# A change to a kernel

A Trainium2 kernel in raw Bass. Each change is traced through the code before it is run; then its result is given, and at the end why.

## The inputs

From the reference program:

~~~python
D_MODEL = 1024
BATCH = 1
SEQ = 256
DEPTH = 2
DEC_BATCH = 8
DEC_SEQ = 1
PAST_LEN = 2048
PAGE_SIZE = 128
N_LAYERS_A = (DEPTH + 1) // 2
N_LAYERS_B = DEPTH // 2
DN_HEADS = 8
DN_DK = 128
DN_DV = 128
DN_QK_W = DN_HEADS * DN_DK
DN_V_W = DN_HEADS * DN_DV
CONV_WIDTH = 4
CONV_CH = 2 * DN_QK_W + DN_V_W
CHUNK = 64
POOL_WINDOWS = (2, 4, 8, 16)
POOL_GROUPS = len(POOL_WINDOWS)
POOL_W = D_MODEL
POOL_GW = POOL_W // POOL_GROUPS
POOL_BUF = max(POOL_WINDOWS) - 1
N_MEM = 256
X_HEADS = 4
X_DH = 128
X_W = X_HEADS * X_DH
D_FF = 2816
N_EXPERTS = 8
TOP_K = 2
D_FF_EXPERT = 3584
A_IN_W = CONV_CH + DN_V_W + 2 * DN_HEADS + X_W
A_MIX_W = DN_V_W + X_W
B_IN_W = POOL_W + X_W
B_MIX_W = POOL_W + X_W
EPS = 1e-6
kernel_name = "hybrid_deltanet_pool_memxattn_decode_step"
_drawn_inputs = setup_inputs
def setup_inputs(seed: int = 0) -> dict:
    key = jax.random.key(seed)
    ks = iter(jax.random.split(key, 40))
    def nrm(shape, scale):
        return jax.random.normal(next(ks), shape, jnp.float32) * scale
    def gain(shape):
        return 1.0 + nrm(shape, 0.1)
    na, nb = N_LAYERS_A, N_LAYERS_B
    return {
        'x_prompt': nrm((BATCH, SEQ, D_MODEL), 1.0),
        'x_sample': nrm((DEC_BATCH, DEC_SEQ, D_MODEL), 1.0),
        'state_dn': nrm((na, DEC_BATCH, DN_HEADS, DN_DK, DN_DV), 0.1),
        'state_dn_conv': nrm((na, DEC_BATCH, CONV_WIDTH - 1, CONV_CH), 1.0),
        'state_pool': nrm((nb, DEC_BATCH, POOL_BUF, POOL_W), 1.0),
        'cache_mem_k': nrm((DEPTH, DEC_BATCH, N_MEM, X_HEADS, X_DH), 1.0),
        'cache_mem_v': nrm((DEPTH, DEC_BATCH, N_MEM, X_HEADS, X_DH), 1.0),
        'mem_prompt': nrm((BATCH, N_MEM, D_MODEL), 1.0),
        'a_norm1': gain((na, D_MODEL)),
        'a_w_in': nrm((na, D_MODEL, A_IN_W), D_MODEL ** -0.5),
        'a_conv_w': nrm((na, CONV_WIDTH, CONV_CH), CONV_WIDTH ** -0.5),
        'a_a_log': jnp.log(jax.random.uniform(next(ks), (na, DN_HEADS), jnp.float32, 1.0, 16.0)),
        'a_dt_bias': -4.0 + nrm((na, DN_HEADS), 0.5),
        'a_o_norm': gain((na, DN_DV)),
        'a_w_out': nrm((na, A_MIX_W, D_MODEL), A_MIX_W ** -0.5),
        'a_norm2': gain((na, D_MODEL)),
        'a_ffn_wi': nrm((na, D_MODEL, 2 * D_FF), D_MODEL ** -0.5),
        'a_ffn_wo': nrm((na, D_FF, D_MODEL), D_FF ** -0.5),
        'b_norm1': gain((nb, D_MODEL)),
        'b_w_in': nrm((nb, D_MODEL, B_IN_W), D_MODEL ** -0.5),
        'b_pool_w': nrm((nb, POOL_GROUPS, POOL_GW, POOL_GW), POOL_GW ** -0.5),
        'b_pool_scale': gain((nb, POOL_W)),
        'b_w_out': nrm((nb, B_MIX_W, D_MODEL), B_MIX_W ** -0.5),
        'b_norm2': gain((nb, D_MODEL)),
        'b_router': nrm((nb, D_MODEL, N_EXPERTS), D_MODEL ** -0.5),
        'b_moe_wi': nrm((nb, N_EXPERTS, D_MODEL, 2 * D_FF_EXPERT), D_MODEL ** -0.5),
        'b_moe_wo': nrm((nb, N_EXPERTS, D_FF_EXPERT, D_MODEL), D_FF_EXPERT ** -0.5),
        'm_norm': gain((DEPTH, D_MODEL)),
        'm_w_k': nrm((DEPTH, D_MODEL, X_W), D_MODEL ** -0.5),
        'm_w_v': nrm((DEPTH, D_MODEL, X_W), D_MODEL ** -0.5),
        'final_norm': gain((D_MODEL,)),
    }
def setup_inputs(seed=0):
    import zlib
    import numpy as np
    out = dict(_drawn_inputs(seed))
    spreads = {}
    factors = {}
    for name, (base, spread) in spreads.items():
        noise = np.random.default_rng([zlib.crc32(name.encode()), seed]).standard_normal(out[name].shape)
        drawn = base * np.exp(spread * noise) if base else spread * noise
        out[name] = __import__('jax').numpy.asarray(drawn.astype(out[name].dtype))
    for name, factor in factors.items():
        out[name] = (out[name] * factor).astype(out[name].dtype)
    return out
~~~

## The kernel

This version passes the check below. Parts that the changes do not touch are left out, as marked.

~~~python
from contextlib import ExitStack
import numpy as np
import concourse.bass as bass
from concourse import mybir
F32 = mybir.dt.float32
F32R = mybir.dt.float32r
I32 = mybir.dt.int32
ALU = mybir.AluOpType
ACT = mybir.ActivationFunctionType
AX = mybir.AxisListType.X
P = 128
D = 1024
KD = D // P
SEQ, NS = 256, 8
# ... lines 15 to 29 left out
E = 8
FE = 3584
KE = FE // P
SG, SL = 3, 32
C = SG * SL
ROUNDS = -(-T // C)
# ... lines 36 to 97 left out
CIOTA = CUNIT + 32
CTIE = CIOTA + P
CINV = CTIE + E * E
CN = CINV + 4 * 16
# ... lines 102 to 107 left out
def build(nc, ins, outs):
    ctx = ExitStack()
    with ctx:
# ... lines 111 to 114 left out
        consts = sb("consts", CN)
# ... lines 116 to 132 left out
        PP = [ctx.enter_context(nc.psum_tensor(f"PP{i}", [P, 1024], F32)) for i in range(4)]
        def bank(b):
            return PP[b // 2][:, (b % 2) * 512:(b % 2) * 512 + 512]
        ident = consts[:, CIDENT:CIDENT + P]
        tri = consts[:, CTRI:CTRI + P]
        stri = consts[:, CSTRI:CSTRI + P]
        neg = consts[:, CNEG:CNEG + P]
        iota = consts[:, CIOTA:CIOTA + P]
        step32 = consts[:, CLVL:CLVL + (LV - 1) * 32].rearrange("p (l j) -> p l j", l=LV - 1)
        pair32 = consts[:, CPAIR:CPAIR + 32]
        unit32 = consts[:, CUNIT:CUNIT + 32]
# ... lines 144 to 257 left out
        xtok = cut(gen, 0, 3 * D).rearrange("p (t c) -> p t c", t=3)
        xs = cut(gen, 10240, SG * KD * SL)
        yslot = cut(gen, 12288, D)
        disp = cut(gen, 13312, 3 * C)
        grow2 = cut(gen, 15424, D)
# ... lines 263 to 266 left out
        home = [cut(hbuf, 0, D), cut(hbuf, D, D), cut(gen, 14400, D)]
# ... lines 268 to 280 left out
        posx = cut(gen, 6360, 3)
# ... lines 282 to 293 left out
        rows = nc.dram_tensor("slot_rows", ((NST + 1) * C, D), F32).ap()
        step_rows = rows.rearrange("(a p) n -> a p n", p=C)
# ... lines 296 to 306 left out
        tsum, troot, tinv = asum[:, 0:6], amx[:, 0:3], ars[:, 0:3]
# ... lines 308 to 314 left out
        def s(name):
            if name not in names:
                names[name] = sem(name)
            return names[name]
# ... lines 319 to 340 left out
        def dense_low(v, n):
            v.wait_ge(s("d_hi"), TURN[n] + 1)
            high, low = halves(n)
            v.tensor_tensor(low, draw[n % DRAW][:, 0:WIDTH[DENSE[n][0]]], high.bitcast(F32), ALU.subtract)\
# ... lines 345 to 356 left out
        def quad(b):
            return slice(32 * b, 32 * b + 32)
# ... lines 359 to 363 left out
        def _(sp):
# ... lines 365 to 368 left out
            for n, (kind, i) in enumerate(DENSE):
                if n == 1:
                    sp.dma_start(memT, ins["mem"].rearrange("p (k t) -> p k t", k=KD)).then_inc(s("memory_loaded"), 16)
                if n == 2:
                    sp.dma_start(hbuf[:, :], ins["x"]).then_inc(s("x_loaded"), 16)
                    sp.dma_start(consts[:, :], ins["consts"]).then_inc(s("consts_loaded"), 16)
                    sp.dma_start(router[:, :], ins["router"]).then_inc(s("consts_loaded"), 16)
                    sp.dma_start(wba[:, :], ins["wba"]).then_inc(s("consts_loaded"), 16)
# ... lines 377 to 400 left out
                if (kind, i) == ("a_out", 0):
                    for x in range(4):
                        sp.wait_ge(s("ain_mm"), 34 if x < 2 else 36)
                        sl = slice(x * DCH, (x + 1) * DCH)
# ... lines 405 to 443 left out
            sp.dma_start(grow2, ins["grow2"]).then_inc(s("consts_loaded"), 16)
# ... lines 445 to 456 left out
            sp.wait_ge(s("xt_tok"), 3)
            sp.dma_start(gfin, ins["gfin"]).then_inc(s("consts_loaded"), 16)
# ... lines 459 to 482 left out
        def _(pool):
# ... lines 484 to 501 left out
            for i in range(NST + 1):
# ... lines 503 to 506 left out
                if i == 1:
                    pool.wait_ge(s("gsum_stored"), 16)
                    for c in range(NCH):
                        pool.dma_start(grows[c], decay_rows[c * H:(c + 1) * H].rearrange("(a x) t -> a (x t)", a=1).to_broadcast([P, H * P]))\
                            .then_inc(s("grows_loaded"), 16)
                pool.dma_start(step_rows[i].rearrange("p (j n) -> p j n", j=4), zrow[0:C].unsqueeze(1).to_broadcast([C, 4, 256]))\
# ... lines 513 to 576 left out
            def sample_values(r):
                pool.tensor_tensor(ublk[r].rearrange("p (n c) -> p n c", c=P), urow.unsqueeze(1).to_broadcast([P, 4, P]),
                                   own16[:, 4 * r:4 * r + 4].unsqueeze(2).to_broadcast([P, 4, P]), ALU.mult).then_inc(s("sd_in"), 1)
            sample_values(0)
            sample_values(1)
            faded(1)
            sample_values(2)
            sample_values(3)
            faded(4)
            faded(6)
            def sent(i):
                pool.wait_ge(s("state_new"), 4 * (i + 1))
                pool.dma_start(outs["state"][i], state[:, i * DCH:(i + 1) * DCH]).then_inc(s(f"state_stored{i // 2}"), 16)
            sent(0)
            faded(7)
            for i in range(1, 4):
                sent(i)
            pool.wait_ge(s("S_done"), 2)
            pool.dma_start(outs["S"], Sb).then_inc(s("kv_S_stored"), 16)
            pool.wait_ge(s("kv_S_stored"), 80)
            pool.memset(diag_b, 0.0).then_inc(s("diag_zero"), 1)
            pool.dma_start(poolbuf, ins["poolbuf"]).then_inc(s("poolbuf_loaded"), 16)
            pool.wait_ge(s("pool_state"), 2)
            store(outs["pool"], pst)
            pool.wait_ge(s("pm_mm"), KD)
# ... lines 602 to 608 stand in the diff
                for j in range(2):
                    pool.indirect_dma_start(rows, bass.IndirectOffsetOnAxis(place_i[0:n, 3 * j + t:3 * j + t + 1], 0),
                                            xtok[0:n, t, :], None).then_inc(s("rows_written"), 16)
            pool.wait_ge(s("y_out"), 1)
            pool.dma_start(step_rows[NST], yslot[0:C]).then_inc(s("y_stored"), 16)
            pool.wait_ge(s("steps_known"), 1)
            last_step = pool.value_load(nsteps_i[0:1, 1:2], min_val=E - 1, max_val=NST - 1)
            pool.wait_ge(s("rows_written"), 96)
            with pool.Fori(0, last_step) as st:
                pool.wait_ge(s("xs_ready"), st + 1)
                following = step_rows[bass.ds(st + 1, 1)].rearrange("a (s p) n -> p (a s) n", s=SG)
                for q in range(4):
                    pool.dma_start(xrow[SL * q:SL * (q + 1)].rearrange("p (s c) -> p s c", s=SG), following[:, :, 2 * P * q:2 * P * (q + 1)])\
                        .then_inc(s("xrow_loaded"), 16)
                pool.wait_ge(s("y_out"), st + 2)
                pool.dma_start(step_rows[bass.ds(st, 1)].rearrange("a p n -> p (a n)"), yslot[0:C]).then_inc(s("y_stored"), 16)
                pool.wait_ge(s("y_stored"), st * 16 + 32)
            pool.wait_ge(s("pos_mm"), 2)
            for j, dst in enumerate((y1, y2)):
                for t in range(3):
                    n = P if t < 2 else NS
                    pool.indirect_dma_start(dst[t][0:n, :], None, rows,
                                            bass.IndirectOffsetOnAxis(place_i[0:n, 3 * j + t:3 * j + t + 1], 0))\
                        .then_inc(s("rows_written" if j else f"y_back{t}"), 16)
        @block.scalar
        def _(a):
            own = [0]
            def link(ins_):
                own[0] += 1
                ins_.then_inc(s("act_own"), 1)
                a.wait_ge(s("act_own"), own[0])
# ... lines 640 to 661 left out
            for k in range(KD):
                a.activation(sqm[:, k * NM:(k + 1) * NM], memT[:, k, :], ACT.Square).then_inc(s("norm_sq"), 1)
# ... lines 664 to 670 left out
            for k in range(KD):
                a.activation(sq[:, k * T:(k + 1) * T], h[:, k, :], ACT.Square).then_inc(s("norm_sq"), 1)
# ... lines 673 to 839 left out
            parts = (slice(0, P), slice(P, T))
# ... lines 841 to 922 left out
            def residual_norm(i, last, b):
                for t in range(KD):
# ... lines 925 to 930 left out
                    a.activation(sq[:, t * T:(t + 1) * T], h[:, t, :], ACT.Square).then_inc(s("norm_sq"), 1)
# ... lines 932 to 963 left out
            sample_exp(1, bank(4))
            a.wait_ge(s("att_o"), 3)
            a.activation(cat_hb[:, H:H + XH, 0:SEQ], PP[0][:, :].rearrange("p (m c) -> p m c", m=XH), ACT.Copy).then_inc(s("m_hi"), 1)
            sample_weights(1, bank(5))
            dense_high(a, AT["b_out", 0])
            pool_high(0)
            pool_high(1)
            dense_high(a, AT["b_out", 1])
            sample_out(1, bank(4))
            a.wait_ge(s("att_o"), 4)
            a.activation(cat_hb[:, H:H + XH, SEQ:T], bank(5)[:, 0:P].rearrange("p (x r) -> p x r", r=32)[:, :, 0:NS], ACT.Copy)\
                .then_inc(s("m_hi"), 1)
            pool_high(2)
            pool_high(3)
            def token_square(t, part, src):
                n = P if t < 2 else NS
                return a.activation(sqx[t][part][0:n, :], (PP[t] if t < 2 else bank(5))[0:n, src], ACT.Square,
                                    accum_out=tsum[0:n, 3 * part + t:3 * part + t + 1])
            for t in range(KD - DSET):
                next_high(AT["b_out", t])
                if t == 4:
                    a.wait_ge(s("xt_mm"), 4)
                    a.wait_ge(s("zeroed"), 6)
                    token_square(2, 0, slice(0, 512))
                    a.activation(home[2][0:NS, 0:512], bank(5)[0:NS, :], ACT.Copy).then_inc(s("xt_out"), 1)
            for t in range(2):
                token_square(t, 0, slice(0, 512))
            a.activation(troot[:, 0:1], epsc[:, 0:1], ACT.Sqrt)
            a.wait_ge(s("xt_mm"), KD)
            for t in range(2):
                token_square(t, 1, slice(512, D))
            token_square(2, 1, slice(0, 512)).then_inc(s("norm_sq"), 1)
            a.activation(home[2][0:NS, 512:D], bank(5)[0:NS, :], ACT.Copy).then_inc(s("xt_out"), 1)
            a.wait_ge(s("norm_ss"), 5)
            a.activation(troot, tsum[:, 0:3], ACT.Sqrt, bias=epsc[:, 0:1], scale=1.0 / D).then_inc(s("norm_rt"), 1)
            for t in range(2):
                a.wait_ge(s("xt_tok"), t + 1)
                a.activation(home[t], PP[t][:, :], ACT.Copy).then_inc(s("xt_out"), 1)
            a.wait_ge(s("rt_sub"), 2)
            a.activation(rr[1], rr[1], ACT.Exp).then_inc(s("gate_exp"), 1)
            a.wait_ge(s("steps_known"), 1)
            last_step = a.value_load(nsteps_i[0:1, 1:2], min_val=E - 1, max_val=NST - 1)
            def expert(st, last):
                for b in range(2):
                    if b:
                        a.wait_ge(s("up_h"), st * (2 * SG) + SG)
                    a.wait_ge(s("w_used"), st * PERX + (16 * b + KD))
                    for g in range(SG):
                        a.activation(esil[g], bank(g)[:, 0:FQ], ACT.Silu).then_inc(s("up_sil"), 1)
                if last:
                    a.wait_ge(s("pos_mm"), 2)
                    a.activation(spread, PP[0][:, 0:3 * 2 * P], ACT.Copy).then_inc(s("xt_hi"), 1)
                    a.activation(yroot[:, 0:1], epsc[:, 0:1], ACT.Sqrt)
# ... lines 1017 to 1029 left out
        def _(v):
            own = [0]
            def link(ins_):
                own[0] += 1
                ins_.then_inc(s("dve_own"), 1)
                v.wait_ge(s("dve_own"), own[0])
            m_lo = [0]
            def low(dst, high_, src, n, k):
                m_lo[0] += 1
                v.wait_ge(s("m_hi"), m_lo[0])
                v.tensor_tensor(dst[:, k * n:(k + 1) * n], src[:, k, :], high_[:, k * n:(k + 1) * n].bitcast(F32), ALU.subtract)\
# ... lines 1041 to 1045 left out
            def add_squares(buf, i, n):
                for k in range(KD):
                    v.wait_ge(s("norm_sq"), i * KD + k + 1)
                    if k:
                        ins_ = v.tensor_tensor(buf[:, k * n:(k + 1) * n], buf[:, k * n:(k + 1) * n], buf[:, (k - 1) * n:k * n], ALU.add)
# ... lines 1051 to 1058 left out
            def memory_low(l):
                for k in range(KD):
# ... lines 1061 to 1063 left out
                    v.scalar_tensor_tensor(out=meml[l][:, k * NM:(k + 1) * NM], in0=memT[:, k, :], scalar=gains[:, g:g + 1],
                                           in1=memh[l][:, k * NM:(k + 1) * NM].bitcast(F32), op0=ALU.mult, op1=ALU.subtract)\
# ... lines 1066 to 1078 left out
            v.tensor_tensor(halves(0)[1][:, 0:DCH // 2], draw[0][:, 0:DCH // 2], halves(0)[0][:, 0:DCH // 2].bitcast(F32), ALU.subtract)\
                .then_inc(s("m_lo"), 1)
            v.wait_ge(s("d_hi"), 1)
            v.tensor_tensor(halves(0)[1][:, DCH // 2:DCH], draw[0][:, DCH // 2:DCH], halves(0)[0][:, DCH // 2:DCH].bitcast(F32),
                            ALU.subtract).then_inc(s("d_lo"), 1)
# ... lines 1084 to 1122 left out
            v.wait_ge(s("consts_loaded"), 48)
            v.reduce_sum(sel16, ident.rearrange("p (g c) -> p c g", g=4)[:, 0:16, :], AX).then_inc(s("zeroed"), 1)
            rk = router[:, :].rearrange("p (k c) -> p k c", k=KD)
            v.tensor_tensor(rk, rk, gains[:, GB2:GB2 + KD].unsqueeze(2).to_broadcast([P, KD, E]), ALU.mult)
# ... lines 1127 to 1130 left out
            dt_b = gains[:, GDT:GDT + H].unsqueeze(1).to_broadcast([P, 3, H])
            link(v.tensor_tensor(gx, gba[:, :, 8:16], dt_b, ALU.add))
            v.scalar_tensor_tensor(out=gax, in0=gx, scalar=-1.0, in1=gx, op0=ALU.mult, op1=ALU.max).then_inc(s("gate_ax"), 1)
            v.wait_ge(s("gate_exp"), 1)
            link(v.tensor_scalar(gb, gb, 1.0, None, ALU.add))
# ... lines 1136 to 1138 left out
            link(v.scalar_tensor_tensor(out=gl, in0=gx, scalar=0.0, in1=gl, op0=ALU.max, op1=ALU.add))
            v.wait_ge(s("gate_exp"), 2)
            link(v.scalar_tensor_tensor(out=gg, in0=gl, scalar=-1.0, in1=gea.unsqueeze(1).to_broadcast([P, 3, H]),
                                        op0=ALU.mult, op1=ALU.mult))
            dg8 = ident[0:NS, 0:NS].unsqueeze(2).to_broadcast([NS, NS, H])
            for i, val in enumerate((gg, gb)):
                v.tensor_tensor(gd[0:NS, 64 * i:64 * i + 64].rearrange("p (b x) -> p b x", x=H),
                                val[0:NS, 2, :].unsqueeze(1).to_broadcast([NS, NS, H]), dg8, ALU.mult)\
# ... lines 1147 to 1154 left out
            def prompt_share(l, t):
# ... lines 1156 to 1158 left out
                v.tensor_tensor(pt, pt, ars[:, 4 * t:4 * t + 4].unsqueeze(2).to_broadcast([P, XH, NM]), ALU.mult)\
# ... lines 1160 to 1168 left out
            def convolved(g):
# ... lines 1170 to 1177 left out
                for j in range(CW):
                    for m in range(2 * g, 2 * g + 2):
# ... lines 1180 to 1182 left out
                        ins_ = v.tensor_scalar(act[:, m, :], pre[:, m, 0:ACTW], tap, None, ALU.mult) if j == 0 else \
                            v.scalar_tensor_tensor(out=act[:, m, :], in0=pre[:, m, j:j + ACTW], scalar=tap,
                                                   in1=act[:, m, :], op0=ALU.mult, op1=ALU.add)
# ... lines 1186 to 1198 left out
            def coefficients():
# ... lines 1200 to 1205 left out
                link(v.tensor_tensor(cnG, lnb, cG, ALU.subtract))
                v.tensor_copy(sgb[:, 64:128], sgt[:, 64:128])
                link(v.tensor_tensor(cdl, cgt[:, 0:16], cnG, ALU.add))
                v.tensor_copy(cgt[:, 16:32], cG).then_inc(s("coef_dif"), 1)
            def decay_mask(c):
# ... lines 1211 to 1213 left out
                v.tensor_tensor(heads128(DT[c] if c else grows[0]), heads128(grows[c]), neg.unsqueeze(1).to_broadcast([P, H, P]), ALU.add)\
# ... lines 1215 to 1243 left out
            def per_head(c, coef):
                return coef[:, c * H:(c + 1) * H].unsqueeze(2).to_broadcast([P, H, P])
# ... lines 1246 to 1269 left out
            def first_blocks(c):
                v.wait_ge(s("dl_z"), c + 1)
                upper = TU[c][:, HALF:2 * HALF]
                link(v.tensor_tensor(heads32(upper), heads32(bank(4 - 2 * c)[:, 0:HALF]), pair32.unsqueeze(1).to_broadcast([P, H, 32]),
                                     ALU.mult))
                link(v.tensor_tensor(heads32(upper), heads32(upper), unit32.unsqueeze(1).to_broadcast([P, H, 32]), ALU.add))
# ... lines 1276 to 1279 left out
            def masked(c):
                v.tensor_tensor(steps[c].rearrange("p (l x j) -> p l x j", l=LV - 1, j=32),
                                heads32(bank(4 - 2 * c)[:, 0:HALF]).unsqueeze(1).to_broadcast([P, LV - 1, H, 32]),
                                step32.unsqueeze(2).to_broadcast([P, LV - 1, H, 32]), ALU.mult).then_inc(s("dl_ym"), 1)
# ... lines 1284 to 1288 left out
            def new_blocks(lv, c):
# ... lines 1290 to 1292 left out
                whole = v.tensor_tensor(lower, lower, bank(4 - 2 * c)[:, 0:HALF], ALU.subtract)
# ... lines 1294 to 1308 left out
            def state_sum(k):
                for i, g in enumerate(groups(k)):
# ... lines 1311 to 1315 left out
                    v.tensor_tensor(state_part(k, g), state_part(k, g), heads128(bank(6 + i)), ALU.add).then_inc(s("state_new"), 1)
            def sample_rows():
# ... lines 1318 to 1322 left out
                link(v.tensor_tensor(u64, v64, t64, ALU.subtract))
# ... lines 1324 to 1328 left out
                v.tensor_tensor(cat[:, 0:H, SEQ:T].rearrange("p x b -> p b x"), as_bx(t64), as_bx(qku), ALU.add)\
# ... lines 1330 to 1376 left out
            parts = (slice(0, P), slice(P, T))
            def gated(c):
                v.wait_ge(s("on_sq"), c + 2)
                cols = slice(c * P, (c + 1) * P)
                v.scalar_tensor_tensor(out=cat[:, 0:H, cols], in0=z[:, :, cols], scalar=gains[:, GON:GON + 1],
                                       in1=heads(PP[2 * c][:, :]), op0=ALU.mult, op1=ALU.mult).then_inc(s("dl_cat"), 1)
            def sample_gated():
                v.wait_ge(s("on_sq"), 1)
                cols = slice(SEQ, T)
# ... lines 1386 to 1390 left out
            def cat_low(k0, k1, cols):
# ... lines 1392 to 1394 left out
                v.tensor_tensor(lo[:, k0:k1, cols], cat[:, k0:k1, cols], hi[:, k0:k1, cols].bitcast(F32), ALU.subtract)\
# ... lines 1396 to 1400 left out
            v.tensor_tensor(vtok[1], vtok[1], PP[1][:, :], ALU.subtract).then_inc(s("dl_vt"), 1)
# ... lines 1402 to 1404 left out
            cat_low(H, H + XH, slice(0, T))
# ... lines 1406 to 1431 left out
            v.tensor_tensor(Sb, Sb, PP[1][:, :], ALU.add).then_inc(s("S_done"), 1)
            state_sum(6)
            def residual(name, chunks, banks, i, g, tiles=range(KD)):
                for t in tiles:
# ... lines 1436 to 1438 left out
                    v.tensor_tensor(h[:, t, :], h[:, t, :], bank(banks[t])[:, 0:T], ALU.add).then_inc(s("h_new"), 1)
# ... lines 1440 to 1444 left out
            def scaled(i, t, g):
                m_lo[0] += 1
                v.wait_ge(s("m_hi"), m_lo[0])
                v.scalar_tensor_tensor(out=ul[i - 1][:, t * T:(t + 1) * T], in0=h[:, t, :], scalar=gains[:, g + t:g + t + 1],
                                       in1=uh[i - 1][:, t * T:(t + 1) * T].bitcast(F32), op0=ALU.mult, op1=ALU.subtract)\
                    .then_inc(s("m_lo"), 1)
                v.wait_ge(s("norm_sq"), i * KD + t + 1)
                if t:
                    ins_ = v.tensor_tensor(sq[:, t * T:(t + 1) * T], sq[:, t * T:(t + 1) * T], sq[:, (t - 1) * T:t * T], ALU.add)
# ... lines 1454 to 1462 left out
            def hidden_low(f):
                v.wait_ge(s("hid_hi"), f + 1)
                sl = slice(f * T, (f + 1) * T)
                v.tensor_tensor(hidl[:, sl], hidf[f % 2], hidh[:, sl].bitcast(F32), ALU.subtract).then_inc(s("hid_lo"), 1)
# ... lines 1467 to 1503 left out
            def pooled(n):
# ... lines 1505 to 1509 left out
                for j in range(g + 1):
                    sh, lo, dst = 1 << j, (2 << j) - 1, pbuf[j % 2]
                    link(v.tensor_tensor(dst[:, :, lo:], frm[:, :, lo:], frm[:, :, lo - sh:PCOL - sh], ALU.add))
                    frm = dst
                return m0, w, own_, frm
            def pool_less(n, m0, w, own_, frm):
# ... lines 1516 to 1518 left out
                v.scalar_tensor_tensor(out=out[:, :, 0:SEQ], in0=frm[:, :, PW:PW + SEQ], scalar=1.0 / w,
                                       in1=own_[:, :, PW:PW + SEQ], op0=ALU.mult, op1=ALU.subtract)
                fs, os = (b[:, :, PW + SEQ:PCOL].rearrange("p m (b j) -> p m b j", j=PW + 1)[:, :, :, PW] for b in (frm, own_))
                link(v.scalar_tensor_tensor(out=out[:, :, SEQ:T], in0=fs, scalar=1.0 / w, in1=os, op0=ALU.mult, op1=ALU.subtract))
                g = 3 - n
                inv = consts[:, CINV + 16 * g:CINV + 16 * g + 16].unsqueeze(1).to_broadcast([P, 2, 16])
                fx = pfix[:, 0:32].rearrange("p (m c) -> p m c", m=2)
                link(v.tensor_tensor(fx, frm[:, :, PW:PW + 16], inv, ALU.mult))
                v.tensor_tensor(out[:, :, 0:16], fx, own_[:, :, PW:PW + 16], ALU.subtract).then_inc(s("pool_d"), 1)
                v.wait_ge(s("pool_d"), n + 1)
            cat_hb, cat_lb = (b.rearrange("p (k t) -> p k t", t=T) for b in (cath[1], catl[1]))
            def attended_low(src, cols):
                m_lo[0] += 1
                v.wait_ge(s("m_hi"), m_lo[0])
                v.tensor_tensor(cat_lb[:, H:H + XH, cols], src, cat_hb[:, H:H + XH, cols].bitcast(F32), ALU.subtract)\
                    .then_inc(s("m_lo"), 1)
            def pool_low(n):
                for q in range(2 * n, 2 * n + 2):
# ... lines 1537 to 1539 left out
                    v.scalar_tensor_tensor(out=cat_lb[:, m, :], in0=bank(POOL_BANK[q])[:, 0:T], scalar=gains[:, GPS + m:GPS + m + 1],
                                           in1=cat_hb[:, m, :].bitcast(F32), op0=ALU.mult, op1=ALU.subtract).then_inc(s("m_lo"), 1)
# ... lines 1542 to 1554 left out
            prompt_share(1, 1)
            pool_less(0, *pooled(0))
            b_evict(7)
            sample_max(1, bank(4))
            sample_share(1)
            next_low(AT["b_in", 3])
            b_evict(8)
            pool_less(1, *pooled(1))
            attended_low(PP[0][:, :].rearrange("p (m c) -> p m c", m=XH), slice(0, SEQ))
            b_evict(9)
            pool_less(2, *pooled(2))
            b_evict(10)
            dense_low(v, AT["b_out", 0])
            pool_low(0)
            b_evict(11)
            pool_less(3, *pooled(3))
            pool_low(1)
            attended_low(bank(5)[:, 0:P].rearrange("p (x r) -> p x r", r=32)[:, :, 0:NS], slice(SEQ, T))
            dense_low(v, AT["b_out", 1])
            pool_low(2)
            pool_low(3)
            pstv = pst.rearrange("p (m c) -> p m c", m=KD)
            v.tensor_copy(pstv[:, :, 0:PW], pin[:, :, SEQ:SEQ + PW]).then_inc(s("pool_state"), 1)
# ... lines 1578 to 1583 stand in the diff
                v.wait_ge(s("bout_mm"), t + 1)
                v.tensor_tensor(h[:, t, :], h[:, t, :], bank(OUT_BANK[t])[:, 0:T], ALU.add).then_inc(s("h_new"), 1)
# ... lines 1586 to 1591 stand in the diff
            rank, sel, gat, mx, pos = rr[0], picked[:, 0:3 * E], rr[3], rr[4], posb[:, 0:3 * E]
# ... lines 1593 to 1616 stand in the diff
            link(v.tensor_scalar(rr[6], sel, 1e4, -1e4, ALU.mult, ALU.add))
# ... lines 1618 to 1628 stand in the diff
            for r in range(1, ROUNDS):
                link(v.scalar_tensor_tensor(out=cnt8[:, 9:10], in0=cnt8[:, 8:9], scalar=float(r * C), in1=cnt8[:, 9:10],
                                            op0=ALU.is_gt, op1=ALU.add))
# ... lines 1632 to 1639 stand in the diff
            link(v.tensor_tensor(rr[1].rearrange("p (t e) -> p t e", t=3), lg, mx[:, 0:3].unsqueeze(2).to_broadcast([P, 3, E]),
                                 ALU.subtract))
            v.tensor_tensor(rr[1].rearrange("p (t e) -> p t e", t=3), rr[1].rearrange("p (t e) -> p t e", t=3),
                            tinv.unsqueeze(2).to_broadcast([P, 3, E]), ALU.mult).then_inc(s("rt_sub"), 1)
            def by_token(b):
                return b.rearrange("p (t e) -> p t e", t=3)
            v.tensor_scalar(first, rank, 0.5, None, ALU.is_lt)
            link(v.tensor_tensor(by_token(far), by_token(pos), iota[:, 0:E].unsqueeze(1).to_broadcast([P, 3, E]), ALU.add))
            v.tensor_scalar(rr[6], pos, C - 0.5, float((E - 1) * C), ALU.is_gt, ALU.mult)
            v.tensor_scalar(rr[7], pos, 2 * C - 0.5, float((E - 1) * C), ALU.is_gt, ALU.mult)
            link(v.scalar_tensor_tensor(out=by_token(far), in0=iota[:, 0:E].unsqueeze(1).to_broadcast([P, 3, E]),
                                        scalar=float(C - 1), in1=by_token(far), op0=ALU.mult, op1=ALU.add))
            link(v.tensor_tensor(far, far, rr[6], ALU.add))
            link(v.tensor_tensor(far, far, rr[7], ALU.add))
            v.wait_ge(s("gate_exp"), 5)
            link(v.tensor_tensor(gat, rr[1], sel, ALU.mult))
            link(v.reduce_sum(mx[:, 0:3], gat.rearrange("p (t e) -> p t e", t=3), AX))
            link(v.reciprocal(mx[:, 0:3], mx[:, 0:3]))
            link(v.tensor_tensor(gat.rearrange("p (t e) -> p t e", t=3), gat.rearrange("p (t e) -> p t e", t=3),
                                 mx[:, 0:3].unsqueeze(2).to_broadcast([P, 3, E]), ALU.mult))
            v.tensor_tensor(rr[6], first, gat, ALU.mult)
            link(v.tensor_tensor(rr[7], first, far, ALU.mult))
            v.reduce_sum(share[:, 0:3], by_token(rr[6]), AX)
            link(v.reduce_sum(place[:, 0:3], by_token(rr[7]), AX))
            link(v.tensor_tensor(first, sel, first, ALU.subtract))
            v.tensor_tensor(rr[6], first, gat, ALU.mult)
            link(v.tensor_tensor(rr[7], first, far, ALU.mult))
# ... lines 1667 to 1672 stand in the diff
            def last_rows():
                link(v.tensor_scalar(base_late, cnt8[:, 9:10], -float(E * C), float(C), ALU.mult, ALU.add))
                link(v.tensor_scalar(rel, place, base_late, None, ALU.add))
                v.tensor_tensor(row_late, rel[:, 0:3], rel[:, 3:6], ALU.max)
                link(v.tensor_scalar(late, rel, -0.5, None, ALU.is_gt))
                link(v.tensor_tensor(share_late, share, late, ALU.mult))
                v.tensor_tensor(share, share, share_late, ALU.subtract)
                link(v.tensor_tensor(share_last, share_late[:, 0:3], share_late[:, 3:6], ALU.add))
                for t in range(3):
                    for at_, n, slots in ((0, 2, iota[:, 0:2 * SL]), (P, 4, iota[:, 2 * SL:C])):
                        v.tensor_scalar(chosen[:, 2 * t * P + at_:2 * t * P + at_ + P].rearrange("p (n c) -> p n c", n=n),
                                        slots.unsqueeze(1).to_broadcast([P, n, P // n]), row_late[:, t:t + 1], None, ALU.is_equal)\
                            .then_inc(s("disp"), 1)
            def collect(t, j):
                n = P if t < 2 else NS
                if j == 0:
                    v.wait_ge(s(f"y_back{t}"), 16)
                else:
                    v.wait_ge(s("rows_written"), 144)
                    v.wait_ge(s("y_sum"), t + 1)
                v.scalar_tensor_tensor(out=y1[t][0:n, :], in0=(y1, y2)[j][t][0:n, :], scalar=share[0:n, 3 * j + t:3 * j + t + 1],
                                       in1=(home, y1)[j][t][0:n, :], op0=ALU.mult, op1=ALU.add).then_inc(s("y_sum"), 1)
            def rows_out(st):
                z1, z2 = bank(6), bank(7)
                for h in range(2):
                    v.tensor_copy(yslot[2 * SL:C, 512 * h:512 * (h + 1)], z2[64 * h:64 * h + SL, :]).then_inc(s("y_part"), 1)
                for h in range(2):
                    v.tensor_copy(yslot[0:2 * SL, 512 * h:512 * (h + 1)], z1[64 * h:64 * (h + 1), :])
                    v.wait_ge(s("y_part"), st * 2 + (h + 1))
                    half = yslot[2 * SL:C, 512 * h:512 * (h + 1)]
                    ins_ = v.tensor_tensor(half, half, z2[64 * h + SL:64 * (h + 1), :], ALU.add)
# ... lines 1704 to 1737 left out
            v.wait_ge(s("xt_out"), 4)
            v.wait_ge(s("consts_loaded"), 80)
# ... lines 1740 to 1742 left out
            def last_part(t, n):
                v.wait_ge(s("pos_mm"), t + 3)
                v.wait_ge(s("y_sum"), 4 + t)
                v.scalar_tensor_tensor(out=y1[t][0:n, :], in0=PP[t][0:n, :], scalar=share_last[0:n, t:t + 1],
                                       in1=y1[t][0:n, :], op0=ALU.mult, op1=ALU.add).then_inc(s("y_sum"), 1)
# ... lines 1748 to 1759 left out
        def _(t_):
# ... lines 1761 to 1816 left out
            pe.wait_ge(s("consts_loaded"), 48)
# ... lines 1818 to 1887 left out
            def row_to_all(out, rows, x):
                at_ = 32 * (x % 4)
                return pe.matmul(out, ident[at_:at_ + 32, at_ + x // 4:at_ + x // 4 + 1].to_broadcast([32, P]),
# ... lines 1891 to 1961 left out
            def cols(c):
                return slice(c * P, (c + 1) * P)
            def head(x):
                return slice(x * P, (x + 1) * P)
# ... lines 1966 to 2168 left out
            for x in range(H):
                col = 32 * (x % 4) + x // 4
                mm = pe.matmul(PP[0][:, head(x)], ident[:, col:col + 1].to_broadcast([P, P]), rs[:, 0:P], start=True, stop=True)
# ... lines 2172 to 2190 left out
            for x in range(H):
                at_, r = 32 * (x % 4), x // 4
                mm = pe.matmul(bank(2 + x % 4)[:, r * (T - P):(r + 1) * (T - P)],
                               ident[at_:at_ + 32, at_ + r:at_ + r + 1].to_broadcast([32, P]),
# ... lines 2195 to 2265 left out
            def routed(k):
                pe.wait_ge(s("h_new"), 2 * KD + max(k + 1, 2))
                if k == 4:
                    pe.wait_ge(s("xt_out"), 1)
                if k == 0:
                    pe.matmul(bank(4)[:, 0:3 * E], ones[:, :], pick[:, 0:1].to_broadcast([P, 3 * E]), start=True, stop=False)
# ... lines 2272 to 2275 left out
                if k == KD - 1:
                    pe.matmul(bank(4)[:, 0:3 * E], ones[:, :], pick[:, 0:1].to_broadcast([P, 3 * E]), start=False, stop=True)                        .then_inc(s("logits_mm"), 1)
# ... lines 2278 to 2326 left out
                    routed(t - 1)
            routed(KD - 1)
            pos = bank(6)[:, 0:4 * E]
            pe.wait_ge(s("h_new"), 3 * KD)
            pe.matmul(pos, ones[:, :], pick[:, 0:1].to_broadcast([P, 4 * E]), start=True, stop=False)
            pe.wait_ge(chunk_loaded[0], 16 * EARLIER[0] + 16)
            def unread(count):
                for _ in range(count):
                    pe.matmul(bank(7), up_of(0)[:, 0:P], up_of(0)[:, 0:512], start=True, stop=True)
            unread(2)
            pe.wait_ge(s("rt_sub"), 1)
            for j in range(2):
                n = 3 - j
                pe.matmul(pos[:, (j + 1) * E:4 * E].rearrange("p (n e) -> p n e", n=n), ones[:, :],
                          picked[:, j * E:(j + 1) * E].unsqueeze(1).to_broadcast([P, n, E]), start=False, stop=False)
            pe.matmul(pos[:, 3 * E:4 * E], ones[0:NS, :], picked[0:NS, 2 * E:3 * E], start=False, stop=False)
            pe.matmul(pos, stri, picked, start=False, stop=True).then_inc(s("pos_mm"), 1)
            unread(2)
            pe.wait_ge(s("rest_zero"), 1)
            for t in range(3):
                pe.wait_ge(s("disp"), t + 1)
                pe.wait_ge(s("xt_tok"), t + 1)
                for g in range(SG):
# ... lines 2350 to 2356 stand in the diff
            fours = pe.value_load(nsteps_i[0:1, 2:3], min_val=1, max_val=2 * ROUNDS - 1)
            def landed(st, i, lap):
                pe.wait_ge(chunk_loaded[i], st * (16 * LOADS[i]) + 16 * (EARLIER[i] + lap + 1))
            def expert(st, last):
                def up(c):
                    b, k = c // 16, c % KD
                    landed(st, UP_SEM[c % RUP], c // RUP)
                    w = up_of(c)
                    for g in range(SG):
                        for q in range(4):
                            at_ = (g * KD + k) * SL
                            mm = pe.matmul(bank((c // KD % 2) * SG + g)[SL * q:SL * (q + 1), 0:FQ], xs[:, at_:at_ + SL],
                                           w[:, q * FQ:(q + 1) * FQ], start=(k == 0), stop=(k == KD - 1))
                    mm.then_inc(s("w_used"), 1)
                def down(j, apart=False):
                    landed(st, j, 2)
                    w = down_of(j)
                    def product(out, quarter, g, k, h):
                        at_ = (g * KE + 2 * j + k) * SL
                        return pe.matmul(out[SL * quarter:SL * (quarter + 1), :], hT[:, at_:at_ + SL],
                                         w[:, k * D + h * 512:k * D + (h + 1) * 512],
                                         start=(j == 0 and (out is z2 or k == 0)), stop=(j == NDOWN - 1 and (out is z2 or k == 1)))
                    for h in range(2):
# ... lines 2380 to 2396 left out
                if last:
                    pe.wait_ge(s("disp"), 9)
# ... lines 2399 to 2415 left out
            for t in range(3):
                n = SL if t < 2 else NS
                for z, done, count in ((1, "xt_lo", 1), (0, "xt_hi", 2)):
                    if t == 0:
                        pe.wait_ge(s(done), count)
                    for x in range(2):
                        rows_ = slice(64 * x, 64 * x + 64)
# ... lines 2423 to 2427 left out
def kernel(**inputs):
    import concourse.bacc as bacc
    from concourse.bass_utils import run_bass_kernel_spmd
    f = {k: np.asarray(v) for k, v in inputs.items()}
    def fm(x):
        t, d = x.shape
        return x.T.reshape(d // P, P, t).transpose(1, 0, 2).reshape(P, -1)
    def tiles(w, per):
        k, n = w.shape
        return w.reshape(k // P, P, n // per, per).transpose(2, 1, 0, 3).reshape(n // per, P, -1)
    def col(g):
        return g.reshape(-1, P).T
    def rows(g):
        return np.broadcast_to(g.reshape(1, -1), (P, g.size))
    w_in = f["a_w_in"][0]
    split = CT * P + H * P
    ff = f["a_ffn_wi"][0]
    ffa = ff.reshape(KD, P, 2, FT, P).transpose(3, 1, 0, 2, 4).reshape(FT, P, -1)
    kc = f["cache_mem_k"]
    vc = f["cache_mem_v"]
    up = f["b_moe_wi"][0].reshape(E, 4, KD, SL, 2, 2, UCH)
    down = f["b_moe_wo"][0].reshape(E, 2, 4, NDOWN, SL, D)
    i = np.arange(P)
    J, I = i[:, None], i[None, :]
    def step_mask(j, i, lv):
        return ((i >> (lv + 1)) == (j >> (lv + 1))) & (((i >> lv) & 1) == 1) & (((j >> lv) & 1) == 0)
# ... lines 2454 to 2460 stand in the diff
                               np.broadcast_to(cinv, (P, 64))], axis=1).astype(np.float32)
    gains = np.concatenate([col(f["a_norm1"]), col(f["a_norm2"]), col(f["b_norm1"]), col(f["b_norm2"]),
                            col(f["final_norm"]), col(f["m_norm"][0]), col(f["m_norm"][1]), col(f["b_pool_scale"]),
                            col(f["a_o_norm"]),
                            f["a_conv_w"][0].reshape(CW, CT, P).transpose(2, 1, 0).reshape(P, -1),
                            rows(f["a_a_log"]), rows(f["a_dt_bias"])], axis=1)
    arrays = {
        "x": fm(np.concatenate([f["x_prompt"][0], f["x_sample"][:, 0]], axis=0)),
        "mem": fm(f["mem_prompt"][0]),
        "gains": gains,
        "consts": consts,
        "gfin": rows(f["final_norm"]),
        "grow2": rows(f["b_norm2"]),
        "wba": np.pad(w_in[:, split:split + 16].reshape(KD, P, 16), ((0, 0), (0, 0), (0, 16))).transpose(1, 0, 2).reshape(P, -1),
        "router": f["b_router"][0].reshape(KD, P, E).transpose(1, 0, 2).reshape(P, -1),
        "convbuf": f["state_dn_conv"][0].reshape(NS, CW - 1, CT, P).transpose(3, 2, 0, 1).reshape(P, -1),
        "poolbuf": f["state_pool"][0].reshape(NS, PW, KD, P).transpose(3, 2, 0, 1).reshape(P, -1),
        "a_in": tiles(np.concatenate([w_in[:, split + 16:], w_in[:, :split]], axis=1), 256),
        "mkv": np.concatenate([tiles(f[n][l], 256) for l in range(2) for n in ("m_w_k", "m_w_v")]),
        "state": f["state_dn"][0].reshape(4, 16, P, P).transpose(0, 2, 1, 3).reshape(4, P, -1),
        "a_out": tiles(f["a_w_out"][0], P),
        "wi": ffa,
        "wo": f["a_ffn_wo"][0].reshape(2, FT // 2, P, KD, P).transpose(3, 0, 2, 1, 4).reshape(2 * KD, P, -1),
        "b_in": tiles(np.concatenate([f["b_w_in"][0][:, D:]] + [f["b_w_in"][0][:, m * P:(m + 1) * P] for m in POOL_ORDER], axis=1), 256),
        "pool": f["b_pool_w"].reshape(1, 4, 2, P, 256).transpose(0, 3, 1, 2, 4).reshape(1, P, -1),
        "b_out": tiles(f["b_w_out"][0], P),
        "w_up": up.transpose(0, 5, 4, 2, 1, 3, 6).reshape(E * NUP, P, UCH),
        "w_down": down.transpose(0, 1, 3, 2, 4, 5).reshape(E, NDOWN, 2, P, D).transpose(0, 1, 3, 2, 4).reshape(E * NDOWN, P, XCH),
    }
    for l in range(2):
        arrays[f"kc{l}"] = kc[l].reshape(4, 2, NM, XH, P).transpose(0, 4, 1, 3, 2).reshape(4, P, -1)
        arrays[f"vc{l}"] = vc[l].reshape(4, 2, MT, P, XH * P).transpose(0, 3, 1, 2, 4).reshape(4, P, -1)
# ... lines 2493 to 2497 left out
    for name, a in arrays.items():
        a = np.ascontiguousarray(a)
# ... lines 2500 to 2506 left out
    S = o["S"].reshape(P, H, P).transpose(1, 0, 2)[None, None]
    cv = o["conv"].reshape(P, CT, 27).transpose(2, 1, 0).reshape(27, CT * P)
    pl = o["pool"].reshape(P, KD, 135).transpose(2, 1, 0).reshape(135, D)
    mk = o["mk"].reshape(2, P, XH, NM).transpose(0, 3, 2, 1)[:, None]
    mv = o["mv"].reshape(2, P, MT, XH, P).transpose(0, 2, 1, 3, 4).reshape(2, 1, NM, XH, P)
    st = o["state"].reshape(4, P, 16, P).transpose(0, 2, 1, 3).reshape(1, NS, H, P, P)
    c = np.ascontiguousarray
    return (c(y[None, :SEQ]), c(y[SEQ:, None]), c(S), c(cv[None, None, :3]), c(pl[None, None, :PW]), c(mk), c(mv), c(st),
            c(cv[3:].reshape(1, NS, CW - 1, CT * P)), c(pl[PW:].reshape(1, NS, PW, D)))
~~~

## The check

Each version is built for the chip and then run in the instruction-level simulator with its race detector on. The run must end, and the outputs must be finite and agree with the reference within bounds. A version can fail by a data race, a semaphore race, a deadlock, NaN or inf, wrong values, a read of memory that it has not written, or a refusal by the build. The simulator fills memory that was never written with NaN and refuses most reads of bytes that still belong to an earlier tile.

## Change 1, to the kernel above

~~~diff
--- before.py
+++ after.py
@@ -602,7 +602,7 @@
             pool.wait_ge(s("bin_mm"), 12)
             pool.memset(xtok[:, 2, :], 0.0).then_inc(s("rest_zero"), 1)
             pool.wait_ge(s("rows_zeroed"), 16 * (NST + 1))
-            pool.wait_ge(s("xt_tok"), 3)
+            pool.wait_ge(s("xt_tok"), 6)
             pool.wait_ge(s("places"), 1)
             for t in range(3):
                 n = P if t < 2 else NS
@@ -1578,6 +1578,11 @@
             for b in range(NS):
                 ins_ = v.tensor_copy(pstv[:, :, PW + PW * b:PW + PW * (b + 1)], psv[:, :, b, 1:PW + 1])
             ins_.then_inc(s("pool_state"), 1)
+            def token_rows(t, half_):
+                n, c = P if t < 2 else NS, slice(512 * half_, 512 * half_ + 512)
+                ins_ = v.tensor_tensor(xtok[0:n, t, c], PP[t][:, c] if t < 2 else home[2][0:n, c], grow2[0:n, c], ALU.mult)
+                if half_:
+                    ins_.then_inc(s("xt_tok"), 1)
             v.memset(picked, 0.0)
             v.memset(tsum, 1.0).then_inc(s("zeroed"), 1)
             for t in range(KD):
@@ -1586,6 +1591,12 @@
                 next_low(AT["b_out", t])
                 if t == 4:
                     v.memset(yslot, 0.0).then_inc(s("y_out"), 1)
+                if t == 6:
+                    v.wait_ge(s("consts_loaded"), 64)
+                    v.wait_ge(s("rest_zero"), 1)
+                    v.wait_ge(s("xt_out"), 1)
+                    for x in (0, 1, 2):
+                        token_rows(x, 0)
             v.wait_ge(s("logits_mm"), 4)
             link(v.tensor_copy(rout, bank(4)[:, 0:3 * E]))
             lg = rout.rearrange("p (t e) -> p t e", t=3)
@@ -1593,24 +1604,16 @@
             mine = lg.unsqueeze(3).to_broadcast([P, 3, E, E])
             other = lg.unsqueeze(2).to_broadcast([P, 3, E, E])
             o1, o2 = (x.rearrange("p (t a b) -> p t a b", t=3, a=E) for x in (rtmp, rtm2))
-            tie = consts[:, CTIE:CTIE + 64].rearrange("p (a b) -> p a b", a=E).unsqueeze(1).to_broadcast([P, 3, E, E])
-            v.tensor_tensor(o1, other, mine, ALU.is_gt)
-            link(v.tensor_tensor(o2, other, mine, ALU.is_equal))
-            link(v.tensor_tensor(o2, o2, tie, ALU.mult))
-            link(v.tensor_tensor(o1, o1, o2, ALU.add))
+            least = consts[:, CTIE:CTIE + 64].rearrange("p (a b) -> p a b", a=E).unsqueeze(1).to_broadcast([P, 3, E, E])
+            link(v.tensor_tensor(o2, other, mine, ALU.subtract))
+            link(v.tensor_tensor(o1, o2, least, ALU.is_ge))
             link(v.reduce_sum(rank.rearrange("p (t e) -> p t e", t=3), o1, AX))
             v.tensor_scalar(sel, rank, 1.5, None, ALU.is_lt).then_inc(s("rt_sub"), 1)
             v.wait_ge(s("norm_sq"), 4 * KD + 1)
             v.tensor_tensor(tsum[:, 0:3], tsum[:, 0:3], tsum[:, 3:6], ALU.add).then_inc(s("norm_ss"), 1)
+            token_rows(0, 1)
             v.wait_ge(s("norm_rt"), 5)
             link(v.reciprocal(tinv, troot))
-            def token_rows(t):
-                n = P if t < 2 else NS
-                v.scalar_tensor_tensor(out=xtok[0:n, t, :], in0=PP[t][:, :] if t < 2 else home[2][0:n, :],
-                                       scalar=tinv[0:n, t:t + 1], in1=grow2[0:n, :], op0=ALU.mult, op1=ALU.mult)\
-                    .then_inc(s("xt_tok"), 1)
-            v.wait_ge(s("consts_loaded"), 64)
-            token_rows(0)
             v.wait_ge(s("pos_mm"), 1)
             v.wait_ge(s("rt_sub"), 1)
             link(v.tensor_copy(posb, bank(6)[:, 0:4 * E]))
@@ -1618,11 +1621,12 @@
             link(v.tensor_tensor(posx, pos.rearrange("p (t e) -> p t e", t=3)[:, :, 0],
                                  rr[6].rearrange("p (t e) -> p t e", t=3)[:, :, 0], ALU.add))
             for t in range(3):
-                v.tensor_scalar(disp[:, t * C:(t + 1) * C], iota[:, 0:C], posx[:, t:t + 1], None, ALU.is_equal).then_inc(s("disp"), 1)
-            token_rows(1)
-            v.wait_ge(s("xt_out"), 2)
-            v.wait_ge(s("rest_zero"), 1)
-            token_rows(2)
+                v.tensor_scalar(disp[:, t * C:(t + 1) * C], iota[:, 0:C], posx[:, t:t + 1], tinv[:, t:t + 1], ALU.is_equal, ALU.mult)\
+                    .then_inc(s("disp"), 1)
+                if t < 2:
+                    if t:
+                        v.wait_ge(s("xt_out"), 2)
+                    token_rows(t + 1, 1)
             v.tensor_copy(cnt8[:, 0:8], posb[:, 3 * E:4 * E])
             link(v.memset(cnt8[:, 9:10], 1.0))
             link(v.reduce_max(cnt8[:, 8:9], cnt8[:, 0:8], AX))
@@ -1632,8 +1636,8 @@
             v.tensor_copy(nsteps_i[:, 0:1], cnt8[:, 9:10])
             v.tensor_scalar(nsteps_i[:, 2:3], cnt8[:, 9:10], 2.0, -1.0, ALU.mult, ALU.add)
             v.tensor_scalar(nsteps_i[:, 1:2], cnt8[:, 9:10], float(E), -1.0, ALU.mult, ALU.add).then_inc(s("steps_known"), 1)
-            v.wait_ge(s("gat_mm"), 1)
             for g in range(SG):
+                v.wait_ge(s("gat_mm"), g + 1)
                 ins_ = v.transpose(xs[:, g * 2 * P:(g + 1) * 2 * P], bank(GATHER_BANK[g])[:, 0:2 * P])
             ins_.then_inc(s("xs_ready"), 1)
             link(v.reduce_max(mx[:, 0:3], lg, AX))
@@ -1667,6 +1671,9 @@
             v.reduce_sum(share[:, 3:6], by_token(rr[6]), AX)
             link(v.reduce_sum(place[:, 3:6], by_token(rr[7]), AX))
             link(v.tensor_scalar(place, place, float(NST * C - 1), None, ALU.min))
+            for t in range(3):
+                n = P if t < 2 else NS
+                v.tensor_scalar(xtok[0:n, t, :], xtok[0:n, t, :], tinv[0:n, t:t + 1], None, ALU.mult).then_inc(s("xt_tok"), 1)
             v.tensor_copy(place_i[:, :], place).then_inc(s("places"), 1)
             v.wait_ge(s("steps_known"), 1)
             last_step = v.value_load(nsteps_i[0:1, 1:2], min_val=E - 1, max_val=NST - 1)
@@ -2350,7 +2357,8 @@
                     for q in range(4):
                         mm = pe.matmul(bank(GATHER_BANK[g])[SL * q:SL * (q + 1), 0:2 * P], disp[:, t * C + g * SL:t * C + (g + 1) * SL],
                                        xtok[:, t, 2 * P * q:2 * P * (q + 1)], start=(t == 0), stop=(t == 2))
-            mm.then_inc(s("gat_mm"), 1)
+                    if t == 2:
+                        mm.then_inc(s("gat_mm"), 1)
             pe.wait_ge(s("xt_out"), 4)
             pe.wait_ge(s("steps_known"), 1)
             last_step = pe.value_load(nsteps_i[0:1, 1:2], min_val=E - 1, max_val=NST - 1)
@@ -2454,7 +2462,7 @@
     q32, f32 = J % 32, I[:, 0:32]
     lvl = [step_mask(q32, f32, lv) for lv in range(1, LV)]
     lvl += [-1.0 * step_mask(q32, f32, 0), q32 == f32]
-    tie = (np.arange(E)[None, :] < np.arange(E)[:, None]).reshape(1, -1)
+    tie = np.where(np.arange(E)[None, :] < np.arange(E)[:, None], 0.0, np.finfo(np.float32).tiny).reshape(1, -1)
     cinv = np.stack([1.0 / np.minimum(np.arange(16) + 1, 2 << g) for g in range(4)]).reshape(1, -1)
     consts = np.concatenate([J == I, J <= I, J < I, np.where(J <= I, 0.0, -1e30)] + lvl
                             + [np.broadcast_to(I, (P, P)), np.broadcast_to(tie, (P, E * E)),
~~~

### Trace

1. Hunks in order.
- Pool's wait before the scatter goes from `xt_tok` 3 to 6.
- A new `token_rows(t, half_)` writes 512 columns of `xtok` from `PP[t]` or `home[2]` times `grow2`, without `tinv`. It increments `xt_tok` only for half 1.
- At `t == 6` of the b_out loop, DVE waits for `consts_loaded` 64, `rest_zero` 1 and `xt_out` 1, then runs half 0 for x = 0, 1, 2.
- Ranking becomes a subtraction and `is_ge` against `least`.
- `token_rows(0, 1)` follows the `norm_ss` increment; the old whole-row function is removed.
- `disp` is multiplied by `tinv`, and halves 1 of tokens 1 and 2 are interleaved with it.
- `gat_mm` counts to 3, one per g, with one wait per transpose.
- `xtok` is scaled by `tinv` late, with three more `xt_tok` increments.
- The host's `tie` becomes 0 or float32 tiny.

2. Does the `xt_tok` count add up? Half 1 for t = 0, 1, 2 gives 1, 2, 3. The late loop gives 4, 5, 6. PE waits for `t + 1`, SP for 3 before `gfin`, and Pool for 6. At 3 every `grow2` read has been issued before the incrementing instruction, as the old third `token_rows` had it. The late scaling precedes `places` on DVE, and DVE needs nothing from Pool's scatter before it, so no cycle shows.

3. Can the late in-place scaling overtake PE's gather? PE reads `xtok` in the gather and increments `gat_mm` at t = 2 for each g. DVE waits for 1, 2 and 3 before its three transposes, and the scaling comes later. The third increment is on the last matmul, and the Trainium skill's TensorE page says matmuls complete in program order. The write follows all reads.

4. Is the normalisation still right? The gather computes disp.T @ xtok. A row of `disp` is now 0 or `tinv` of its token, so the product equals the old scaled one up to rounding. For t = 2 partitions 8 to 127, `v.memset(tsum, 1.0)` keeps `tinv` finite and `xtok[:, 2, :]` is zero there. The two pointer scalars `posx` and `tinv` start at partition 0; the left-out declarations hide their dtype. `tinv` is closed by `link(v.reciprocal(tinv, troot))`.

5. Ranking: `o2 = other - mine`, `o1 = o2 >= least`. For b < a, `least` is 0, so greater or equal counts. For b >= a it is tiny, so only a strictly greater value counts; the diagonal 0 >= tiny is false. That matches the old greater-plus-tie rule, apart from differences below tiny. Both writes are linked before the next read.

6. `gat_mm` per g: PE may be writing bank `GATHER_BANK[1]` while DVE transposes `GATHER_BANK[0]`. The list's values are left out. With distinct entries the engines are in different banks; g = 2's transpose waits for 3.

7. Do the new waits at `t == 6` block? `rest_zero` needs Pool past `pool_state` 2, incremented before this loop, and `bin_mm` 12. `xt_out` 1 needs ACT at its own t = 4, hence `xt_mm` 4 and `zeroed` 6; the `tsum` memset precedes the loop. `consts_loaded` 64 needs SP's `grow2` load; SP's lines before it are left out. No printed line forms a cycle.

8. Are the bytes of the half-0 reads ready? `xt_out` 1 follows ACT's `a.wait_ge(s("xt_mm"), 4)`, and ACT itself later squares columns 0:512 of `PP[0]` and `PP[1]` on no further `xt_mm` wait. So columns 0:512 are written. PE's later transposes fill columns 512 onward, which are banks 1 and 3, while half 0 reads banks 0 and 2. PE does not clash. For x = 2, `home[2]` columns 0:512 are covered by `xt_out` 1, and columns 512:1024 by the wait for 2 before half 1.

9. Who else reads banks 0 and 2 then? ACT, after its loop `for t in range(KD - DSET)`, runs `token_square(0, 0, ...)` and `token_square(1, 0, ...)`, reading `PP[0][:, 0:512]` and `PP[1][:, 0:512]`. These stand after the instruction that raises `xt_out` to 1. DVE's `token_rows(0, 0)` and `token_rows(1, 0)` need only `xt_out` 1 from ACT, besides `bout_mm` 7 from PE. Does any wait place the squares before or after? The first increment after them is `norm_sq`, on `token_square(2, 1, ...)`, and DVE waits for it (`4 * KD + 1`) only after the loop and the ranking. The `d_hi` waits in `next_low` can at most reach ACT's last `next_high`, which is before the squares. In the other direction, the squares wait for nothing that DVE does at t = 6; ACT's `xt_mm` KD comes after them.

10. Does the pair matter, both being reads? The Trainium skill's PSUM page lists reads against reads of two engines on one bank and quadrant as `PSUM_COLLISION`, ScalarE with VectorE included, with wrong data for the readers. The old code kept that rule: its `token_rows(0)` came after `norm_rt` 5, behind all squares, and `a.wait_ge(s("xt_tok"), t + 1)` holds each `home[t]` copy until DVE has read `PP[t]`. That wait still serves half 1, as `token_rows(0, 1)` sits behind the `norm_sq` wait. Half 0 has no such line: ACT squares bank 0 or bank 2 while DVE may multiply from the same bank, all 128 partitions on both sides.

11. Remaining place: `xtok` tokens 0 and 1 are written earlier, in `gen` words 0 to 2047. The `rest_zero` wait puts this behind `pm_mm` KD and `bin_mm` 12. What else lived there is in left-out lines, so nothing is concluded.

12. Weighing: counts, values and waits hold in the printed lines. The one exposed place is the unordered pair of step 9, a bank conflict of ACT and DVE on banks 0 and 2. It depends on the checker counting two reads. No value fault ranks above it. The forecast is a PSUM bank conflict reported as a race, with a pass quite possible if reads against reads are not counted.

Verdict before the run: it fails with a data race (chance of passing: 45 in 100).

### Result

The version failed with a data race.

~~~text
PsumBankConflict: PSUM bank conflict (core 0): DVE READ(PP0) and the earlier Activation READ(PP0) both use PSUM bank 0, partitions 0-31, and nothing orders them: the earlier instruction is Activation instruction #486 and engine DVE is only synchronized with Activation instructions through #485.
Prior Instruction I-2783 : ACT Activation out=[dt.float32@ubuf_set:[[2112, 128], [1, 512]], dt.float32@small_set+584:[[840, 128], [1, 1]]] in=[dt.float32@PP0_set:[[1024, 128], [1, 512]], 0, 1, 0] func=ActivationFunctionType.Square 
Current Instruction I-4219 : DVE TensorTensor wait:S[xt_out]>=1 out=[dt.float32@gen_67_set:[[17896, 128], [1, 512]]] in=[dt.float32@PP0_set:[[1024, 128], [1, 512]], dt.float32@gen_67_set+15424:[[17896, 128], [1, 512]]] op=AluOpType.mult 
~~~

## Trying a fix

Step 9 found this pair. Activation instruction #486 (I-2783) is the `Square` of `PP0`'s first 512 columns; DVE I-4219 is `token_rows(0, 0)`, whose wait for `xt_out` 1 does not reach it, and DVE is only synchronized through #485. Bank 0 is named; bank 2 needs the same order.

~~~diff
--- before.py
+++ after.py
@@ -988,5 +988,6 @@
                     a.activation(home[2][0:NS, 0:512], bank(5)[0:NS, :], ACT.Copy).then_inc(s("xt_out"), 1)
             for t in range(2):
-                token_square(t, 0, slice(0, 512))
+                ins_ = token_square(t, 0, slice(0, 512))
+            ins_.then_inc(s("gate_exp"), 1)
             a.activation(troot[:, 0:1], epsc[:, 0:1], ACT.Sqrt)
             a.wait_ge(s("xt_mm"), KD)
@@ -1596,4 +1597,5 @@
                     v.wait_ge(s("rest_zero"), 1)
                     v.wait_ge(s("xt_out"), 1)
+                    v.wait_ge(s("gate_exp"), 5)
                     for x in (0, 1, 2):
                         token_rows(x, 0)
@@ -1656,5 +1658,5 @@
             link(v.tensor_tensor(far, far, rr[6], ALU.add))
             link(v.tensor_tensor(far, far, rr[7], ALU.add))
-            v.wait_ge(s("gate_exp"), 5)
+            v.wait_ge(s("gate_exp"), 6)
             link(v.tensor_tensor(gat, rr[1], sel, ALU.mult))
             link(v.reduce_sum(mx[:, 0:3], gat.rearrange("p (t e) -> p t e", t=3), AX))
~~~

The second half-0 square raises `gate_exp` to 5, and DVE waits for 5 before its half-0 rows, so banks 0 and 2 are free of ACT. The later `Exp` makes 6, and its wait moves from 5 to 6. No semaphore is added. The squares need nothing that DVE does after the new wait. The risks are a left-out wait on `gate_exp` past 4, and a fault over `xtok` or `GATHER_BANK` that the first one hid. Chance of passing: 79 in 100.

The patched version passed the check.

The run confirms that one more increment of `gate_exp` and one more wait on it, with the later wait raised from 5 to 6, order the half-0 squares before DVE's rows, and that no left-out wait on it broke; the patched version was not run on a chip. The fault is cured. DVE's half-0 rows give up their overlap with both squares; `token_rows(2, 0)` reads `home[2]`, needs only `xt_out` 1 from ACT, and could stand before the new wait.

## Why change 1 failed

The deciding rule is that two engines may not use one PSUM bank and quadrant at once, reads included. It comes from the message and from the PSUM page of the Trainium skill. In the passing kernel `token_rows(0)` stood behind the `norm_sq` and `norm_rt` waits, hence behind all squares.

A chip is exposed too: the page measured overlapping streams of ScalarE reads and VectorE reads on one bank and quadrant raising `PSUM_COLLISION` in 20 of 20 executes, and says that colliding readers mostly get wrong data. Whether they overlap here was not run.

The trace in hindsight. Steps 9 and 10 decided it, and both hold. The result settles step 12's doubt whether reads against reads are counted: they are. The same pair on bank 2 is likely, and was not shown by the failing run. Steps 4, 6, 7 and 11 rested partly on left-out lines, as they said; the patched version changes none of those lines, and it passed.

To carry over. When a PSUM read is moved on one engine, check that every access of another engine to the same bank and quadrant, reads included, is ordered before or after it, and not only the write of the data; an increment placed before a later read of the bank does not order that read.
